# A change to a kernel

A Trainium2 kernel in Tile. Each change is traced through the code before it is run; then its result is given, and at the end why.

## The inputs

From the reference program:

~~~python
D_MODEL = 1024
BATCH = 1
SEQ = 512
DEPTH = 2
GRID_W = 64
CTX_LEN = 256
N_MIXERS = 2
N_ATTN_LAYERS = (DEPTH + 1) // 2
N_SSD_LAYERS = DEPTH // 2
EPS = 1e-6
HEAD_DIM = 64
N_HEADS = D_MODEL // HEAD_DIM
N_KV_HEADS = N_HEADS // 4
GQA_GROUP = N_HEADS // N_KV_HEADS
Q_DIM = N_HEADS * HEAD_DIM
KV_DIM = N_KV_HEADS * HEAD_DIM
QKV_DIM = Q_DIM + 2 * KV_DIM
Q_BLOCK = 128
ROPE_THETA = 10000.0
ROPE_AXIS_DIM = HEAD_DIM // 2
D_INNER = 2 * D_MODEL
SSM_HEAD_DIM = 64
N_SSM_HEADS = D_INNER // SSM_HEAD_DIM
N_SSM_GROUPS = 8
HEADS_PER_GROUP = N_SSM_HEADS // N_SSM_GROUPS
D_STATE = 128
D_CONV = 5
CHUNK = 128
GN = N_SSM_GROUPS * D_STATE
CONV_DIM = D_INNER + 2 * GN
SSD_IN_DIM = D_INNER + CONV_DIM + 2 * N_SSM_HEADS
D_FF = 2816
FFN_CONV = 3
kernel_name = "hybrid_gqa_ssd_prefix_dit_block"
~~~

The reference program's inputs, by name, type and shape:

~~~text
x: float32 [1, 512, 1024]
c: float32 [1, 1024]
ctx: float32 [1, 256, 1024]
c_ctx: float32 [1024]
ada_w: float32 [2, 1024, 6144]
ada_b: float32 [2, 6144]
norm_mix_w: float32 [2, 1024]
norm_ffn_w: float32 [2, 1024]
attn_w_qkv: float32 [1, 1024, 1536]
attn_q_norm: float32 [1, 64]
attn_k_norm: float32 [1, 64]
attn_w_o: float32 [1, 1024, 1024]
ssd_w_in: float32 [1, 1024, 6208]
ssd_conv_w: float32 [1, 5, 4096]
ssd_conv_b: float32 [1, 4096]
ssd_dt_bias_f: float32 [1, 8, 4]
ssd_dt_bias_b: float32 [1, 8, 4]
ssd_a_log_f: float32 [1, 8, 4]
ssd_a_log_b: float32 [1, 8, 4]
ssd_d: float32 [1, 8, 4]
ssd_norm_w: float32 [1, 2048]
ssd_w_out: float32 [1, 2048, 1024]
ffn_w_up: float32 [2, 1024, 5632]
ffn_conv_w: float32 [2, 3, 2816]
ffn_conv_b: float32 [2, 2816]
ffn_w_down: float32 [2, 2816, 1024]
~~~

## The kernel

This version passes the check below. Parts that the changes do not touch are left out, as marked.

~~~python
from contextlib import ExitStack
import numpy as np
import concourse.bass as bass
from concourse import mybir
P = 128
F32 = mybir.dt.float32
F32R = mybir.dt.float32r
AF = mybir.ActivationFunctionType
ALU = mybir.AluOpType
AX = mybir.AxisListType
PSUM = bass.MemoryType.PSUM
D = 1024
KT = D // P
L = 512
C = 256
T = L + C
HD = 64
NH = 16
NKV = 4
FF = 2816
NFT = FF // P
EPS = 1e-6
PC = {}
_n = 0
def _col(name, n):
    global _n
    PC[name] = _n
    _n += n
# ... lines 29 to 45 left out
NPAR = _n
CST_IDENT, CST_BLK, CST_SEL, CST_COS, CST_SIN = 0, 128, 130, 132, 132 + L
NCST = 132 + 2 * L
class Ctx:
    pass
def t3(g, name, dt=F32, n=T):
    return g.t3p.tile([P, n], dt, tag="t3", bufs=g.n3, name=name)
def t4(g, name, dt=F32):
    return g.p.tile([P, 1024], dt, tag="t4", bufs=10, name=name)
def _r(ap):
    return ap.bitcast(F32)
def split(g, src, hi, lo, lo_engine="dve", pin=False):
    nc = g.nc
    keep = g.tc.keep_in_program_order if pin else lambda i: i
    keep(nc.scalar.copy(hi, src))
    eng = nc.vector if lo_engine == "dve" else nc.gpsimd
    keep(eng.tensor_tensor(lo, src, _r(hi), ALU.subtract))
def load_w(g, dram, lo_engine="dve", pin=False):
    st = t4(g, "wst")
    wh = t4(g, "wh", F32R)
    wl = t4(g, "wl", F32R)
    g.nc.sync.dma_start(st, dram)
    split(g, st, wh, wl, lo_engine=lo_engine, pin=pin)
    return wh, wl
def mm3(g, w, outs, first, last):
    wh, wl = w
    mm = g.nc.tensor.matmul
    for out, (ah, al) in outs:
        mm(out, wh, ah, start=first, stop=False)
        mm(out, wh, al, start=False, stop=False)
    for out, (ah, al) in outs:
        mm(out, wl, ah, start=False, stop=last)
def ada(g, src, layer, chunks, m0, nm, big=True):
    nc = g.nc
    cols = nm * len(chunks) * P
    per = (1024 if big else T) // cols
    st = []
    for k0 in range(0, KT, per):
        n = min(per, KT - k0)
        t = t4(g, "wada") if big else t3(g, "wada")
        t = t[:, : n * cols]
        nc.sync.dma_start(t, src[:, k0 * cols : (k0 + n) * cols])
        st += [t[:, k * cols : (k + 1) * cols] for k in range(n)]
    yield 0
    ps = Bank(g, "ps_ada")
    n = cols // 4
    for k in range(KT):
        for j in range(4):
            nc.tensor.matmul(ps[32 * j : 32 * j + 32, 0:n], g.sc32[:, k, :], st[k][:, j * n : (j + 1) * n],
                             start=k == 0, stop=k == KT - 1)
    tr = g.t3p.tile([P, 512], F32, tag="t2", bufs=6, name="ada_tr")[:, 0:n]
    nc.vector.transpose(tr, ps[:, 0:n])
    yield BREAK
    tr = tr.rearrange("p (a m r) -> p a m r", a=len(chunks), r=32)
    for i, ch in enumerate(chunks):
        modulation(g, tr[:, i, :, 0:2], layer, ch, m0, nm)
    yield BREAK
def modulation(g, ps, layer, ch, m0, nm, nv=2):
    nc = g.nc
    c0 = PC[f"adab{layer}"] + ch * KT + m0
    md = g.mod[layer][ch][:, m0 : m0 + nm, :nv]
    nc.vector.tensor_tensor(md, ps, g.par[:, c0 : c0 + nm].unsqueeze(2).broadcast_to([P, nm, nv]), ALU.add)
    if ch in (1, 4):
        n0 = PC[("nmix" if ch == 1 else "nffn") + str(layer)] + m0
        nc.vector.scalar_tensor_tensor(g.moda[layer][ch][:, m0 : m0 + nm, :nv], md, 1.0,
                                       g.par[:, n0 : n0 + nm].unsqueeze(2).broadcast_to([P, nm, nv]),
                                       ALU.add, ALU.mult)
def ada_dve(g):
    nc = g.nc
    cb = g.t3p.tile([P, 2 * D], F32, name="cb")
    nc.sync.dma_start(cb, g.I["cflat"].broadcast_to([P, 2 * D]))
    follow(g, nc.scalar.activation(cb, cb, AF.Silu))
    for layer, ch, nv in [(0, 5, 2)] + [(1, ch, 2 if ch < 2 else 1) for ch in range(6)]:
        md = g.mod[layer][ch]
        for m in range(KT):
            w = g.t3p.tile([P, D], F32, tag="wada", bufs=3, name="wada")
            nc.sync.dma_start(w, g.I["adaT"][(ch + 1 if layer else 0) * KT + m])
            for v in range(nv):
                junk = g.t3p.tile([P, D], F32, tag="junk", bufs=1, name="junk")
# ... lines 125 to 128 left out
BREAK = object()
class Fill:
    def __init__(self):
        self.q, self.cool, self.left = [], {}, 0.0
    def add(self, gen):
        self.q.append(gen)
    def run(self, us):
        self.left = min(self.left, 0.0) + us
        self.cool = {g: n - 1 for g, n in self.cool.items() if n > 1}
        for g in list(self.q):
            while self.left > 0 and g not in self.cool:
                r = next(g, None)
                if r is None:
                    self.q.remove(g)
                    break
                if r is BREAK:
                    self.cool[g] = 3
                    self.left -= 1.0
                else:
                    self.left -= r
    def require(self, gen):
        for _ in gen:
            pass
        if gen in self.q:
            self.q.remove(gen)
    def drain(self):
        for g in self.q:
            for _ in g:
                pass
        self.q = []
def follow(g, bi):
    if g.last_act is not None:
        g.tc.add_manual_dep(bi.ins, g.last_act.ins.name, mybir.DependencyInfo(
            mybir.DependencyClass.NoSync, mybir.DependencyReason.DATA), reason="order of tables")
    g.last_act = bi
def ln_exp(g):
    follow(g, g.nc.scalar.preload_act_table_set("natural_log_exp_and_others"))
def rstd_rows(g, sq, n, cols, width, name, bank):
    nc = g.nc
    c = cols.shape[-1]
    nt = n // P
    ps = bank(f"ss{name}")
    for t in range(nt):
        nc.tensor.matmul(ps[:, t * c : (t + 1) * c], sq[:, t * P : (t + 1) * P], cols, start=True, stop=True)
    small = lambda nm: g.p.tile([P, nt * c], F32, tag="rst", bufs=8, name=nm)
    a, y, u = small("rsa"), small("rsy"), small("rsu")
    nc.vector.tensor_scalar(a, ps[:, : nt * c], 1.0 / width, EPS, ALU.mult, ALU.add)
    for f in ((lambda: nc.scalar.activation(y, a, AF.Ln)), (lambda: nc.scalar.activation(y, y, AF.Exp, scale=-0.5))):
        follow(g, f()) if g.tables else f()
    nc.vector.tensor_tensor(u, y, a, ALU.mult)
    nc.vector.scalar_tensor_tensor(u, y, -0.5, u, ALU.mult, ALU.mult)
    rb = t3(g, f"rb{name}", n=n)
    wide = lambda v: v.unsqueeze(2).broadcast_to([P, nt * c, P // c])
    nc.vector.scalar_tensor_tensor(rb.rearrange("p (a b) -> p a b", b=P // c), wide(u), 1.5, wide(y), ALU.add, ALU.mult)
    yield BREAK
    out = []
    for t0 in range(0, nt, 4):
        pt = bank(f"rsT{name}")
        for t in range(t0, min(nt, t0 + 4)):
            nc.tensor.transpose(pt[:, (t - t0) * P : (t - t0 + 1) * P], rb[:, t * P : (t + 1) * P], g.ident)
        yield (pt, t0 * P, min(n, (t0 + 4) * P))
def parts(x, a=0, b=1 << 30):
    x = x if isinstance(x, list) else [x]
    out, c = [], 0
    for ap in x:
        n = ap.shape[-1]
        lo, hi = max(a, c), min(b, c + n)
        if lo < hi:
            out.append((ap[:, lo - c : hi - c], lo - a, hi - a))
        c += n
    return out
def htiles(g, n, name):
    return tuple(g.p.tile([P, n], F32R, tag=f"h{n}", bufs=16, name=f"{p}{name}") for p in ("hh", "hl"))
def modulated(g, hl, x, rs, a, b, layer, ca, cb, v, m, pool=False):
    nc = g.nc
    n = b - a
    t = t3(g, "ht", n=n)
    for ap, c0, c1 in parts(x[m], a, b):
        nc.vector.scalar_tensor_tensor(t[:, c0:c1], ap, g.moda[layer][ca][:, m, v : v + 1], rs[:, c0:c1],
                                       ALU.mult, ALU.mult)
    bias = g.mod[layer][cb][:, m, v : v + 1]
    hi, lo = (h[:, a:b] for h in hl)
    if pool:
        nc.scalar.activation(t, t, AF.Identity, bias=bias)
        nc.scalar.copy(hi, t)
        nc.gpsimd.tensor_tensor(lo, t, _r(hi), ALU.subtract)
        return
    nc.scalar.activation(hi, t, AF.Identity, bias=bias)
    nc.vector.scalar_tensor_tensor(lo, t, bias, _r(hi), ALU.add, ALU.subtract)
SEGS = {1: [(1, 0, C)], 0: [(0, 0, L // 2), (0, L // 2, L)]}
def ending(streams):
    return [s for i in reversed(range(len(streams))) for s in SEGS[i]]
def S(g, name):
    return g.ps.tile([P, 1024], F32, tag="S", bufs=2, name=name)
def Bank(g, name):
    return g.ps.tile([P, 512], F32, tag="B", bufs=4, name=name)
class Norm:
    def __init__(self, g, layer, ca, cb, streams, name):
        self.g, self.a, self.name, self.streams = g, (layer, ca, cb), name, streams
        self.h = [[htiles(g, n, f"{name}{i}_{m}") for m in range(KT)] for i, (n, v) in enumerate(streams)]
        self.acc = {}
    def sq(self, seg, x, m):
        i, a, b = seg
        nc = self.g.nc
        sq = t3(self.g, f"sq{self.name}", n=b - a)
        for ap, c0, c1 in parts(x[i][m], a, b):
            nc.scalar.activation(sq[:, c0:c1], ap, AF.Square)
        if m in (0, 6):
            self.acc[seg, m] = sq
            return
        acc = self.acc[seg, 6 if m == 7 else 0]
        (nc.vector if m == 7 else nc.gpsimd).tensor_tensor(acc, acc, sq, ALU.add)
        if m == 7:
            nc.vector.tensor_tensor(acc, acc, self.acc[seg, 0], ALU.add)
    def gen(self, seg, x, lag=2):
        i, a, b = seg
        g, nc, n = self.g, self.g.nc, b - a
        for _ in range(lag):
            yield
        rows = rstd_rows(g, self.acc[seg, 6], n, g.ones[:, :1], D, self.name, lambda nm: Bank(g, nm))
        next(rows)
        for _ in range(lag):
            yield
        rs = t3(g, f"rs{self.name}", n=n)
        nc.scalar.copy(rs, next(rows)[0][:, :n])
        for m in range(KT):
            modulated(g, self.h[i][m], x[i], rs, a, b, *self.a, self.streams[i][1], m,
                      pool=m in ((1, 4) if a else (1, 3, 5, 7)))
            yield
def gemm_in(g, tiles, h, off, segs):
    for run in segs:
        for ps, w in tiles:
            for k in range(KT):
                ks = slice(k * P, (k + 1) * P)
                mm3(g, (w[0][:, ks], w[1][:, ks]),
                    [(ps[:, off[i] + a : off[i] + b], tuple(t[:, a:b] for t in h[i][k])) for i, a, b in run],
                    k == 0, k == KT - 1)
                yield
def firsts(g, *units):
    return [load_w(g, u) for u in units]
def first_tiles(g, ws, norm, bg):
    ends = ending(norm.streams)
    tiles = [(S(g, "ps_first"), w) for w in ws]
    for _ in gemm_in(g, tiles, norm.h, (0, L), [[s] for s in ends]):
        next(bg, None)
    for _ in bg:
        pass
    return [ps for ps, _ in tiles]
def attention(g, fill, X, late):
    nc, I = g.nc, g.I
    S64 = slice(0, 64), slice(64, 128)
    Bk, Sb = (lambda name: Bank(g, name)), (lambda name: S(g, name))
    t2 = lambda name, dt=F32: g.t3p.tile([P, 512], dt, tag="t2", bufs=6, name=name)
    g.h = [[htiles(g, n, f"a{i}_{m}") for m in range(KT)] for i, n in enumerate((L, C))]
    hl, hc = g.h
    kn = g.par[:, PC["kn"] : PC["kn"] + 1]
    ET = mybir.EngineType
# ... lines 286 to 289 left out
    slabs = []
    spare = [("pr", 3, 1024)] * 3 + [("acc", 1, 1024)] + [("mrow", 2, T)] * 2 + [("o", 2, T)] * 2
    def slab_tile(name):
        if not spare:
            return t3(g, name, F32R)
        tag, bufs, n = spare.pop(0)
        return g.t3p.tile([P, n], F32R, tag=tag, bufs=bufs, name=name)[:, :W6]
    def slab():
        k = len(slabs)
        slabs.append(None)
        st = t4(g, "wst")[:, :W6]
        nc.sync.dma_start(st, I["wslab"][k])
        yield
        slabs[k] = hi, lo = slab_tile("wsh"), slab_tile("wsl")
        split(g, st, hi, lo, lo_engine="pool" if k < 7 else "dve")
    loads = [slab() for _ in range(KT)]
    xs = [[X[:, m, c0:c1] for m in range(KT)] for c0, c1 in ((0, L), (L, T))]
    next(mods[0])
    next(loads[0])
    nc.sync.dma_start(g.cst, I["cst"][:, :CST_COS])
    for m in range(1, 5):
        next(mods[m])
        next(loads[m])
        if m == 2:
            for a in range(0, KT, 4):
                nc.sync.dma_start(X[:, a : a + 4, L:], I["ctxT"][a * P : (a + 4) * P].rearrange("(k p) t -> p k t", p=P))
    warm = Bk("warm")
    def warmth(n):
        for _ in range(n):
            nc.tensor.matmul(warm[:, :P], g.ones, g.ones, start=True, stop=True)
    warmth(38)
    acc = t3(g, "acc", n=L)
    for m in range(KT):
        sq = t2("sql") if m else acc
# ... lines 324 to 327 left out
    g.qn8 = g.const.tile([P, 1], F32, name="qn8")
    nc.vector.tensor_scalar(g.qn8, g.par[:, PC["qn"] : PC["qn"] + 1], HD ** -0.5, None, ALU.mult)
    e = g.p.tile([P, 2 * KT], F32, name="silu")
    nc.scalar.activation(e, g.cin, AF.Exp, scale=-1.0)
# ... lines 332 to 338 left out
    rsl, _, _ = next(norm)
# ... lines 340 to 346 left out
    def k_step(m, j, out, h):
        ks = slice(j * P, (j + 1) * P)
        mm3(g, tuple(w[:, ks] for w in slabs[m]), [(out, h[m])], m == 0, m == KT - 1)
    for m in range(KT):
# ... lines 351 to 368 left out
        for j in range(6):
            if m + 1 < KT and j == 0:
                next(mods[m + 1])
            k_step(m, j, pl[j], hl)
            if m + 1 < KT:
                if j == 0:
                    next(loads[m + 1], None)
                if j == 0 + 1:
                    next(mods[m + 1])
                    modulated(g, hl[m + 1], xs[0], rsl, 0, L, 0, 1, 0, 0, m + 1)
            if m >= 4 and j == 1:
                for a in (2 * m - 8, 2 * m - 7):
                    modulated(g, hc[a], xs[1], rsc, 0, C, 0, 1, 0, 1, a, pool=True)
    for _ in mods:
        next(_, None)
    man.__exit__(None, None, None)
    nc.sync.dma_start(g.cs, I["cst"][:, CST_COS:])
    raw = [t3(g, f"raw{j}") for j in range(6)]
    for j in range(6):
        nc.scalar.copy(raw[j][:, :L], pl[j])
    wv = []
    vt = [g.t3p.tile([P, NKV * HD], F32, name=f"v{t}") for t in range(T // P)]
    def values():
        for t in range(T // P):
            h, c0 = (hl, t * P) if t < 4 else (hc, t * P - L)
            ps = Bk("ps_v")
            for k in range(KT):
                w = tuple(w[:, (k % 4) * 256 : (k % 4 + 1) * 256] for w in wv[k // 4])
                ah, al = (a[:, c0 : c0 + P] for a in h[k])
                for i, (s, mv) in enumerate(((ah, w[0]), (ah, w[1]), (al, w[0]))):
                    nc.tensor.matmul(ps[:, :256], s, mv, start=k == 0 and i == 0, stop=k == KT - 1 and i == 2)
                yield 0.32
            nc.scalar.copy(vt[t], ps[:, :256])
    def normed(qs, gain, eng):
        sq = t3(g, "qsq")
        nc.scalar.activation(sq, qs, AF.Square)
        nc.scalar.activation(qs, qs, AF.Identity, scale=gain)
        sw = t2("qsw")
        for b in range(4):
            nc.sync.dma_start(sw[32 * (b ^ 1) : 32 * (b ^ 1) + 32], qs[32 * b : 32 * b + 32, :L])
        eng.tensor_tensor(qs[:, :L], qs[:, :L], g.cos, ALU.mult)
        eng.tensor_tensor(sw, sw, g.sin, ALU.mult)
        eng.tensor_tensor(qs[:, :L], qs[:, :L], sw, ALU.add)
        for r in rstd_rows(g, sq, T, g.blk, HD, "q", Bk):
            if r is not BREAK:
                pt, c0, c1 = r
                nc.vector.tensor_tensor(qs[:, c0:c1], qs[:, c0:c1], pt[:, : c1 - c0], ALU.mult)
            yield BREAK
    k2 = {}
    def keys(j, qs, eng):
        yield from normed(qs, kn, eng)
        nat = t3(g, f"kh{j}", F32R), t3(g, f"kl{j}", F32R)
        swp = t3(g, f"khs{j}", F32R), t3(g, f"kls{j}", F32R)
        split(g, qs, *nat)
        for a, b in zip(swp, nat):
            for e in range(2):
                nc.sync.dma_start(_r(a)[S64[e]], _r(b)[S64[1 - e]])
        k2[2 * j], k2[2 * j + 1] = (nat, swp), (swp, nat)
        yield 0
    qprep = {}
    qraw = {p: raw[j] for p, j in ((0, 1), (1, 2), (2, 4), (3, 5))}
    def qproj(p):
        st = t4(g, "wst")
        nc.sync.dma_start(st, I["wq"][p - 4])
        yield
        w = t4(g, "wh", F32R), t4(g, "wl", F32R)
        split(g, st, *w, lo_engine="pool")
        yield
        qs = qraw[p] = t3(g, "qs")
        for h, c0, n in ((hc, L, C), (hl, 0, L)):
            ps = Bk("ps_q")
            for k in range(KT):
                ks = slice(k * P, (k + 1) * P)
                mm3(g, (w[0][:, ks], w[1][:, ks]), [(ps[:, :n], h[k])], k == 0, k == KT - 1)
                yield 3 * n / 2400
            nc.scalar.copy(qs[:, c0 : c0 + n], ps[:, :n])
    def queries(p, eng):
        qs = qraw[p]
        yield from normed(qs, g.qn8, eng)
        qprep[p] = t3(g, "qh", F32R), t3(g, "ql", F32R)
        split(g, qs, *qprep[p])
        yield 0
    onesr = g.const.tile([P, P], F32R, name="onesr")
    nc.scalar.copy(onesr, g.ones)
    id2 = g.const.tile([P, HD], F32, name="id2")
    for h in S64:
        nc.gpsimd.tensor_copy(id2[h], g.ident[h, h])
    small = lambda name, dt=F32: g.p.tile([P, 2, T // P], dt, tag="mx", bufs=4, name=name)
    class Pair:
        def __init__(self, p):
            self.p, self.kv = p, p // 2
            self.todo = []
        def maxima(self):
            qh, kh = qprep[self.p][0], [h for h, _ in k2[self.kv]]
            lat, ctx, mz = small("ma"), small("mb"), small("mz")
            def scores(ts, k0, n, out):
                ps = Sb("ps_m")
                for i, t in enumerate(ts):
                    for e in range(2):
                        nc.tensor.matmul(ps[:, 512 * e + n * i : 512 * e + n * i + n], qh[S64[e], t * P : (t + 1) * P],
                                         kh[e][S64[e], k0 : k0 + n], start=True, stop=True)
                nc.vector.reduce_max(out[:, :, ts[0] : ts[-1] + 1], ps.rearrange("p (e t k) -> p e t k", e=2, k=n),
                                     axis=AX.X, negate=True)
            scores((4, 5), L, C, lat)
            nc.vector.tensor_copy(ctx[:, :, 4:], lat[:, :, 4:])
            yield
            for t in (0, 2):
                scores((t,), 0, L, lat)
                yield
                scores((t + 1,), 0, L, lat)
                yield
                scores((t, t + 1), L, C, ctx)
                if t:
                    for e in range(2):
                        for h in range(2):
                            nc.vector.tensor_tensor(mz.rearrange("p h t -> p t h")[S64[e], :, h], lat[S64[h], e],
                                                    ctx[S64[h], e], ALU.min)
                    self.diag = g.t3p.tile([P, T], F32R, tag="mrow", bufs=2, name=f"diag{self.p}")
                    v = self.diag.rearrange("p (t h q) -> p t h q", h=2, q=64)
                    for h in range(2):
                        nc.vector.tensor_tensor(v[:, :, h], id2.unsqueeze(1).broadcast_to([P, T // P, 64]),
                                                mz[:, h].unsqueeze(2).broadcast_to([P, T // P, 64]), ALU.mult)
                yield
        def steps(self):
            (qh, ql), kk = qprep[self.p], k2[self.kv]
            po = acc = None
            o = g.t3p.tile([P, T], F32, tag="o", bufs=2, name=f"o{self.p}")
            def values(po, pr, t, off, n, first, last):
                v = vt[t][:, self.kv * HD : (self.kv + 1) * HD]
                for e in range(2):
                    nc.tensor.matmul(po[S64[e], :n], v, pr[:, 512 * e + off : 512 * e + off + n], start=first, stop=last)
            def final(po, ps, acc, out):
                n = out.shape[-1]
                for e in range(2):
                    nc.tensor.matmul(ps[S64[e], :n], g.ones[:, :HD], acc[:, n * e : n * e + n], start=True, stop=True)
                y, u = t2("y")[:, :n], t2("u")[:, :n]
                nc.scalar.activation(y, ps, AF.Ln)
                nc.scalar.activation(y, y, AF.Exp, scale=-1.0)
                nc.vector.tensor_tensor(out, po, y, ALU.mult)
                nc.vector.scalar_tensor_tensor(u, ps, -1.0, y, ALU.mult, ALU.mult)
                nc.vector.scalar_tensor_tensor(out, u, 2.0, out, ALU.add, ALU.mult)
            def later_lat(po, pr, t, acc):
                values(po, pr, t, 0, L, t == 0, t == 5)
                if t == 5:
                    final(po, Bk("ps_sum"), acc, o[:, :L])
            def later_ctx(pr, acc):
                pc = Bk("ps_oc")
                for t in range(2):
                    values(pc, pr, 4 + t, C * t, C, t == 0, t == 1)
                final(pc[:, :C], pc[:, C:], acc, o[:, L:])
                if self.p < 6:
                    nc.sync.dma_start(odram[self.p], o)
            prev = None
            for t in range(7):
                ps, pr = Sb("ps_s"), g.t3p.tile([P, 1024], F32, tag="pr", bufs=3, name="pr")
                for q0, n, k0, off in (((0, L, t * P, 0),) if t < 6 else ((L, C, L, 0), (L, C, L + P, C))):
                    q, k = slice(q0, q0 + n), slice(k0, k0 + P)
                    outs = [ps[:, 512 * e + off : 512 * e + off + n] for e in range(2)]
                    for i, (a, b) in enumerate(((0, qh), (1, qh), (0, ql))):
                        for e in range(2):
                            nc.tensor.matmul(outs[e], kk[e][a][S64[e], k], b[S64[e], q], start=i == 0, stop=False)
                    for e in range(2):
                        nc.tensor.matmul(outs[e], onesr[S64[e]], self.diag[S64[e], q], start=False, stop=True)
                nc.scalar.activation(pr, ps, AF.Exp)
                if t == 0:
                    po = Bk("ps_o")
                elif t == 1:
                    acc = g.t3p.tile([P, 1024], F32, tag="acc", bufs=1, name="acc")
                    nc.vector.tensor_tensor(acc, prev, pr, ALU.add)
                elif t < 6:
                    nc.vector.tensor_tensor(acc, acc, pr, ALU.add)
                else:
                    acc = t2("accc")
                    halves = pr.rearrange("p (e k q) -> p e k q", e=2, k=2)
                    nc.vector.tensor_tensor(acc.rearrange("p (e q) -> p e q", e=2), halves[:, :, 0], halves[:, :, 1], ALU.add)
                prev = pr
                yield (lambda t=t, pr=pr, po=po, acc=acc: later_lat(po, pr, t, acc)) if t < 6 else (
                    lambda pr=pr, acc=acc: later_ctx(pr, acc))
            g.o.append(o)
    early = [keys(0, raw[0], nc.vector), queries(0, nc.vector)]
    for n, j in enumerate((0, 1, 2, 4, 5, 3)):
        ps = Bk("ps_c")
        for k in range(KT):
            k_step(k, j, ps[:, :C], hc)
        nc.scalar.copy(raw[j][:, L:], ps[:, :C])
        if n in (1, 3):
            wv.append(load_w(g, I["wv"][len(wv)], pin=True))
        for i in {1: "k", 2: "q", 3: "kk", 4: "qqk", 5: "q"}.get(n, ""):
            next(early[i == "q"])
    vals = values()
    for gen in early:
        for _ in gen:
            next(vals)
            next(vals)
    qgen = {p: queries(p, nc.gpsimd) for p in range(1, 8)}
    kgen = keys(1, raw[3], nc.gpsimd)
    g.oT = []
    odram = [g.dp.tile([P, T], F32, name=f"odram{p}") for p in range(6)]
    def osplit(p):
        hl_, hc_ = htiles(g, L, f"ol{p}"), htiles(g, C, f"oc{p}")
        o = g.o[p]
        if p < 6:
            o = t3(g, f"od{p}")
            nc.sync.dma_start(o, odram[p])
        split(g, o[:, :L], *hl_)
        split(g, o[:, L:T], *hc_)
        g.oT.append((hl_, hc_))
    adas, fill.q = list(fill.q), []
    items = [adas.pop(0) if o == "a" else qproj(int(o)) for o in "a4a567aaaa"]
    tails = []
    def stream():
        for it in items[:2]:
            next(it)
        yield
        for i, it in enumerate(items):
            if i + 2 < len(items):
                next(items[i + 2])
            if i + 1 < len(items) and i + 1 in (1, 3, 4, 5):
                next(items[i + 1])
            if i in (1, 3, 4, 5):
                yield from it
            else:
                next(it)
                tails.append([2, it])
                yield 1.95
    def spread(us):
        nonlocal owed
        for e in list(tails):
            e[0] -= 1
            if e[0] == 0:
                for _ in e[1]:
                    pass
                tails.remove(e)
        owed += us
        while owed > 0:
            r = next(side, None)
            if r is None:
                return
            owed -= r
    owed, side = 0.0, stream()
    prep = {0: qgen[3], 1: kgen, 2: qgen[4], 3: qgen[5], 4: qgen[6], 5: qgen[7]}
    g.o = []
    pairs = [Pair(p) for p in range(NH // 2)]
    m = pairs[0].maxima()
    for i, _ in enumerate(vals):
        if i % 5 == 2:
            next(m, None)
        if i % 6 == 5:
            next(qgen[1], None)
        if i in (12, 26, 30, 34):
            next(qgen[2], None)
        if i == 20:
            next(side)
    for gen in (m, qgen[1], qgen[2]):
        for _ in gen:
            pass
    late_step = None
    for p in range(NH // 2):
        m = iter(())
        if p < 7:
            m = pairs[p + 1].maxima()
        if p == 6:
            for _ in side:
                pass
            for _, gen in tails:
                for _ in gen:
                    pass
        for t, todo in enumerate(pairs[p].steps()):
            next(m, None)
            if late_step:
                late_step()
            late_step = todo
            if t == 0:
                if p == 6:
                    for i in range(5):
                        osplit(i)
                    late()
            if p == 7 and t == 3:
                osplit(5)
                osplit(6)
            if p < 6:
                if t in (0, 3, 4, 5):
                    next(prep[p])
                if t == 6:
                    for _ in prep[p]:
                        pass
                spread(1.04)
            else:
                fill.run(2.9)
    late_step()
    osplit(7)
def down(g, ws, acts, gate, streams, x, order, norm=None, ms=range(KT), side=iter(())):
    nc = g.nc
    bg = iter(())
    for group in order:
        for m in ms:
            cols = slice(m * P, (m + 1) * P)
            ps = [(i, a, b, Bank(g, f"ps_d{i}")[:, : b - a]) for i, a, b in group]
            for i, a, b, o in ps:
                for k, (wh, wl) in enumerate(ws):
                    mm3(g, (wh[:, cols], wl[:, cols]), [(o, tuple(t[:, a:b] for t in acts[k][i]))],
                        k == 0, k == len(ws) - 1)
            for i, a, b, o in ps:
                for ap, c0, c1 in parts(x[i][m], a, b):
                    v = streams[i][1]
                    nc.vector.scalar_tensor_tensor(ap, o[:, c0:c1], gate[:, m, v : v + 1], ap, ALU.mult, ALU.add)
                if norm:
                    norm.sq((i, a, b), x, m)
            next(bg, None)
            next(side, None)
        if norm:
            for _ in bg:
                pass
            bg = norm.gen(group[0], x, 2)
    return bg
def ffn(g, layer, streams, x, h, first, nxt=None, side=iter(()), after=()):
    nc, I = g.nc, g.I
    ns = len(streams)
    tot = sum(n for n, _ in streams)
    off = [0, L]
# ... lines 689 to 691 left out
    def gemm(t):
        if t % NFT == 0:
            ps = first[t // NFT]
        else:
            w = load_w(g, I["wup"][layer, t])
            if t % NFT == 1:
                out = []
                for i in range(ns):
                    ps = Bank(g, "ps_up1")
                    for _ in gemm_in(g, [(ps, w)], h, (0, 0), [[s] for s in whole[0] if s[0] == i]):
                        pass
                    out.append((ps, [i]))
                return [(ps[:, : streams[i][0]], off[i], off[i] + streams[i][0], i) for ps, (i,) in out]
            ps = S(g, "ps_up")
            for _ in gemm_in(g, [(ps, w)], h, off, [[s] for s in whole[0]]):
                pass
        return [(ps[:, :tot], 0, tot, None)]
    def up(f):
        pg = gemm(f)
        cv = t3(g, "cv", n=tot)
        w0, w1, w2 = (c[:, f : f + 1] for c in cw)
        for ps, a, b, _ in pg:
# ... lines 714 to 721 left out
        for _ in range(some):
            next(side, None)
        pu = gemm(NFT + f)
        for _ in range(some):
            next(side, None)
        hd = t3(g, "hd", n=tot)
        for ps, a, b, _ in pu:
            nc.vector.tensor_tensor(hd[:, a:b], cv[:, a:b], ps, ALU.mult)
        hi, lo = t3(g, "hdh", F32R, n=tot), t3(g, "hdl", F32R, n=tot)
# ... lines 731 to 737 left out
    acts, pend, wf = {}, None, []
    def flush(fs, order, norm=None, after=None):
        ws = [load_w(g, I["wdown"][layer, f * P : (f + 1) * P]) for f in fs]
        if after:
            wf.extend(firsts(g, *after))
        return down(g, ws, [acts.pop(f) for f in fs], gate, streams, x, order, norm, side=side)
    for fs in segs:
# ... lines 745 to 749 left out
    for _ in side:
# ... lines 751 to 754 left out
def ssd(g, x, norm, wf, bg, close):
    nc, I, tc = g.nc, g.I, g.tc
# ... lines 757 to 760 left out
    pool = lambda n, **k: ph.enter_context(tc.tile_pool(name=n, bufs=1, **k))
    dp = pool("dram", space=bass.MemoryType.DRAM)
    xd = dp.tile([D, L], F32, name="xd")
# ... lines 764 to 767 left out
    TW = L + 2 + C
    t3 = lambda g, nm, dt=F32: g.t3p.tile([P, TW], dt, tag="t3", bufs=g.n3, name=nm)
    t2 = lambda nm, dt=F32, n=512: g.t3p.tile([P, n], dt, tag="t2", bufs=39, name=nm)
    small = lambda nm, shape: g.t3p.tile(shape, F32, name=nm)
    tok = lambda t: slice(t * P + (2 if t >= 4 else 0), (t + 1) * P + (2 if t >= 4 else 0))
    def gemm(w, streams):
        ps = S(g, "ps_in")
        for _ in gemm_in(g, [(ps, w)], h, (0, L), [[(i, 0, (L, C)[i])] for i in streams]):
            pass
        return ps
    H2 = 64
    ps = ps_dt
# ... lines 780 to 782 left out
    TH = T // 2
# ... lines 784 to 786 left out
        hs, src = slice(i * H2, (i + 1) * H2), ps[i * H2 : (i + 1) * H2, i * TH : (i + 1) * TH]
        nc.scalar.activation(e[hs], src, AF.Abs, bias=par("dtb", 0)[hs])
        nc.scalar.activation(dt[hs], src, AF.Relu, bias=par("dtb", 0)[hs])
    follow(g, nc.scalar.activation(e, e, AF.Exp, scale=-1.0))
# ... lines 791 to 809 left out
    ad, ead = dp.tile([H2, L], F32, name="ad"), dp.tile([H2, L], F32, name="ead")
    for dst, src in ((ad, acs), (ead, la)):
# ... lines 812 to 818 left out
    late = []
    def conv(ps, j, both, cv):
# ... lines 821 to 827 left out
        for tap in (0, 1, 3, 4):
            i = nc.vector.scalar_tensor_tensor(cv, raw[:, tap : tap + n], par(f"sw{tap}", j), cv, ALU.mult, ALU.add)
            while late:
                g.tc.add_manual_dep(i.ins, late.pop().ins.name, mybir.DependencyInfo(
# ... lines 832 to 836 left out
    def inproj(gi):
        G = Group()
# ... lines 839 to 844 left out
        for name, i, st in (("B", 2, (1, 0)), ("C", 3, (0,))):
# ... lines 846 to 858 left out
    acc = [None]
    def core(gi, G):
        xt = g.t3p.tile([P, nt, 256], F32, tag="xt", bufs=1, name="xt")
        for t0, t1 in ((0, 2), (2, 4), (4, nt)):
# ... lines 863 to 870 left out
        for t0, t1 in ((0, 4), (4, nt)):
# ... lines 872 to 874 left out
            nc.scalar.copy(Bt[:, t0 * P : t1 * P], pt[:, : (t1 - t0) * P])
        def weighted(d, t0, t1):
            w = t3(g, "xw")[:, : (t1 - t0) * 256].rearrange("p (t r q) -> p t r q", r=4, q=HD)
            h0 = d * 32 + 4 * gi
            nc.vector.tensor_tensor(w, xt[:, t0:t1].rearrange("p t (r q) -> p t r q", q=HD),
                                    dw[:, t0:t1, h0 : h0 + 4].unsqueeze(3).broadcast_to([P, t1 - t0, 4, HD]), ALU.mult)
            return {t: w[:, t - t0].rearrange("p r q -> p (r q)") for t in range(t0, t1)}
        st = []
# ... lines 883 to 909 left out
        W = []
        for r in range(4):
            hd = 4 * gi + r
            E = []
# ... lines 914 to 935 left out
        for pr in range(2):
# ... lines 937 to 1016 left out
    xn = [[g.p.tile([P, C], F32, tag="h256", bufs=16, name=f"x{m}{i}") for i in range(2)] for m in range(KT)]
# ... lines 1018 to 1021 left out
    def ysplit():
        j = len(ys)
        w = par("snw", j)
        hi, lo = htiles(g, L, f"y{j}") if j < 8 else (t2("yh", F32R), t2("yl", F32R))
        nc.scalar.activation(hi, gated[j], AF.Identity, scale=w)
        nc.vector.scalar_tensor_tensor(lo, gated[j], w, _r(hi), ALU.mult, ALU.subtract)
        ys.append((hi, lo))
    gate = g.mod[1][2]
    rs = t2("rsy")
    def add_out(m, ps, a, b):
        t = t2("wot")
        nc.vector.scalar_tensor_tensor(t[:, a:b], ps, gate[:, m, 0:1], rs[:, a:b], ALU.mult, ALU.mult)
        for ap, c0, c1 in parts(xn[m], a, b):
            nc.vector.tensor_tensor(ap, ap, t[:, a + c0 : a + c1], ALU.add)
    po = [S(g, "ps_wo") for _ in range(2)]
    pm = [po[i // 2][:, (i % 2) * 512 : (i % 2) * 512 + L] for i in range(4)]
    def m_tile(m, ws, ps, a, b, ks, bg=iter(())):
        for k in ks:
            c0 = (k % 8) * P
            mm3(g, tuple(w[:, c0 : c0 + P] for w in ws[k // 8]), [(ps, tuple(t[:, a:b] for t in ys[k]))],
                k == 0, k == 15)
            if k % 2:
                next(bg, None)
# ... lines 1045 to 1065 left out
    for m in range(4):
        for seg in SEGS[0]:
            nxt.sq(seg, [xn], m)
    for m in (4, 5):
        if m > 4:
            ws, ps = wm(m), Bank(g, "ps_wo")
            m_tile(m, ws, ps, 0, L, range(16))
        add_out(m, ps, 0, L)
        for seg in SEGS[0]:
            nxt.sq(seg, [xn], m)
    wt = [wm(m) for m in (6, 7)]
    wf = firsts(g, I["wup"][1, 0], I["wup"][1, NFT])
    bg = iter(())
    for seg in SEGS[0]:
        _, a, b = seg
        for m in (6, 7):
            ps = Bank(g, "ps_wo")[:, : b - a]
            m_tile(m, wt[m - 6], ps, a, b, range(16), bg)
            add_out(m, ps, a, b)
            nxt.sq(seg, [xn], m)
        for _ in bg:
            pass
        bg = nxt.gen(seg, [xn], 2 if a == 0 else 4)
    first = first_tiles(g, wf, nxt, bg)
    ph.close()
    return [xn], nxt, first
def body(nc, tc, I, out, dbg=None):
    g = Ctx()
    g.nc, g.tc, g.I = nc, tc, I
    g.last_act, g.tables = None, False
    es = ExitStack()
    pool = lambda n, st=es, **k: st.enter_context(tc.tile_pool(name=n, bufs=1, **k))
    g.const, g.p = pool("const"), pool("p")
    g.ps = g.t3p = None
    phx, pha = ExitStack(), ExitStack()
    X = pool("x", phx).tile([P, KT, T], F32, name="X")
    g.t3p, g.n3 = pool("pa", pha), 18
    g.dp = pool("adram", pha, space=bass.MemoryType.DRAM)
    g.ps = pool("ps", space=PSUM)
    cst = g.cst = g.const.tile([P, CST_COS], F32, name="cst")
    g.cs = g.t3p.tile([P, 2 * L], F32, name="cs")
    g.cos, g.sin = g.cs[:, :L], g.cs[:, L:]
    g.par = g.const.tile([P, NPAR], F32, name="par")
    for m in range(0, KT, 2):
        nc.sync.dma_start(X[:, m : m + 2, :L], I["xT"][m * P : (m + 2) * P].rearrange("(k p) t -> p k t", p=P))
    nc.sync.dma_start(g.par, I["par"])
    g.ident, g.blk, g.sel = (cst[:, a:b] for a, b in
                             ((CST_IDENT, CST_IDENT + P), (CST_BLK, CST_BLK + 2), (CST_SEL, CST_SEL + 2)))
    g.ones = g.const.tile([P, P], F32, name="ones")
    nc.vector.memset(g.ones, 1.0)
    g.sc32 = g.const.tile([P, KT, 32], F32, name="sc32")
    nc.vector.memset(g.sc32, 0.0)
    tc.keep_in_program_order(nc.scalar.preload_act_table_set("natural_log_exp_and_others"))
    g.cin = g.par[:, PC["cc"] : PC["cc"] + 2 * KT]
    g.mod = [[g.const.tile([P, KT, 2], F32, name=f"mod{i}{c}") for c in range(6)] for i in range(2)]
    g.moda = [{c: g.const.tile([P, KT, 2], F32, name=f"moda{i}{c}") for c in (1, 4)} for i in range(2)]
    fill = Fill()
    for i in range(6):
        fill.add(ada(g, I["adaB"][i], 0, (2 + i // 2,), 4 * (i % 2), 4))
    streams = [(L, 0), (C, 1)]
    x = [[X[:, m, a:b] for m in range(KT)] for a, b in ((0, L), (L, T))]
    def project(fs):
        ws = [load_w(g, I["w_o"][f * P : (f + 1) * P]) for f in fs]
        yield 0
        for i in range(2):
            for m in range(KT):
                down(g, ws, [g.oT[f] for f in fs], g.mod[0][2], streams, x, [[(i, 0, streams[i][0])]], ms=[m])
                yield 3 * len(fs) * streams[i][0] / 2400
    def late():
        for fs in ((0, 1, 2), (3, 4), (5, 6, 7))[:-1]:
            fill.add(project(fs))
    attention(g, fill, X, late)
    fill.drain()
    g.tables = True
    nrm = Norm(g, 0, 4, 3, streams, "f0")
    ws = [load_w(g, I["w_o"][f * P : (f + 1) * P]) for f in ((0, 1, 2), (3, 4), (5, 6, 7))[-1]]
    wf = firsts(g, I["wup"][0, 0], I["wup"][0, NFT])
    bg = down(g, ws, [g.oT[f] for f in ((0, 1, 2), (3, 4), (5, 6, 7))[-1]], g.mod[0][2], streams, x, [[s] for s in ending(streams)], nrm)
    first = first_tiles(g, wf, nrm, bg)
    pha.close()
    phf = ExitStack()
    g.t3p, g.n3 = pool("pf", phf), 24
    def dump():
        for m in range(KT):
            for i in range(2):
                nc.sync.dma_start(out[m * P : (m + 1) * P, i * L : i * L + streams[i][0]], x[i][m])
        return phf.close(), phx.close(), es.close()
    if dbg and dbg.get("stage") == 1:
        return dump()
    nxt = Norm(g, 1, 1, 0, streams, "s")
    bg, wf = ffn(g, 0, streams, x, nrm.h, first, nxt, ada_dve(g), (I["wdt"], I["win"][0]))
    if dbg and dbg.get("stage") == 2:
        return dump()
    def close():
        phf.close()
        phx.close()
    x, nrm, first = ssd(g, x, nxt, wf, bg, close)
    phf = ExitStack()
    g.t3p, g.n3 = pool("pg", phf), 24
    if not (dbg and dbg.get("stage") == 3):
        ffn(g, 1, [(L, 0)], x, nrm.h, first)
    for m in range(KT):
        for ap, c0, c1 in parts(x[0][m]):
            nc.sync.dma_start(out[m * P : (m + 1) * P, c0:c1], ap)
    phf.close()
    es.close()
def host(inputs):
    f = {k: np.asarray(v) for k, v in inputs.items()}
    ct = np.ascontiguousarray
    def tilesM(w):
        return ct(w.reshape(KT, P, -1, P).transpose(2, 1, 0, 3)).reshape(-1, P, KT * P)
    par = np.zeros((P, NPAR), np.float32)
    def put(name, v):
        v = np.ascontiguousarray(v).reshape(-1, P).T
        par[:, PC[name] : PC[name] + v.shape[1]] = v
# ... lines 1181 to 1192 left out
    for nm, key in (("alog", "ssd_a_log"), ("dtb", "ssd_dt_bias")):
        par[:, PC[nm]] = np.tile(np.concatenate([f[key + "_f"][0].reshape(-1), f[key + "_b"][0].reshape(-1)]), 2)
# ... lines 1195 to 1201 left out
    par[:, PC["qn"]] = np.tile(f["attn_q_norm"][0][perm], 2)
    par[:, PC["kn"]] = np.tile(f["attn_k_norm"][0][perm], 2)
# ... lines 1204 to 1219 left out
    cst[:, CST_COS : CST_COS + L] = np.tile(cos, (4, 1))
# ... lines 1221 to 1239 left out
def kernel(**inputs):
# ... lines 1241 to 1245 left out
    aps = {
        k[3:]: nc.dram_tensor(k, a.shape, mybir.dt.from_np(a.dtype), kind="ExternalInput").ap()
        for k, a in arrays.items()
    }
    out = nc.dram_tensor("out_dram", (D, L), F32, kind="ExternalOutput").ap()
# ... lines 1251 to 1255 left out
~~~

## The check

Each version is built for the chip and then run in the instruction-level simulator with its race detector on. The run must end, and the outputs must be finite and agree with the reference within bounds. A version can fail by a data race, a semaphore race, a deadlock, NaN or inf, wrong values, a read of memory that it has not written, or a refusal by the build. The simulator fills memory that was never written with NaN and refuses most reads of bytes that still belong to an earlier tile. Tile gives a tile its slot at its first write; tiles of one tag take their slots in the order in which the code first writes them, while other ready work may be reordered; a deadlock over slots is found when the kernel is built.

## Change 1, to the kernel above

~~~diff
--- before.py
+++ after.py
@@ -57,9 +57,10 @@
 def split(g, src, hi, lo, lo_engine="dve", pin=False):
     nc = g.nc
     keep = g.tc.keep_in_program_order if pin else lambda i: i
-    keep(nc.scalar.copy(hi, src))
+    cast = keep(nc.scalar.copy(hi, src))
     eng = nc.vector if lo_engine == "dve" else nc.gpsimd
     keep(eng.tensor_tensor(lo, src, _r(hi), ALU.subtract))
+    return cast
 def load_w(g, dram, lo_engine="dve", pin=False):
     st = t4(g, "wst")
     wh = t4(g, "wh", F32R)
@@ -161,6 +162,9 @@
         g.tc.add_manual_dep(bi.ins, g.last_act.ins.name, mybir.DependencyInfo(
             mybir.DependencyClass.NoSync, mybir.DependencyReason.DATA), reason="order of tables")
     g.last_act = bi
+def behind(g, bi, other):
+    g.tc.add_manual_dep(bi.ins, other.ins.name, mybir.DependencyInfo(
+        mybir.DependencyClass.NoSync, mybir.DependencyReason.DATA), reason="kept behind")
 def ln_exp(g):
     follow(g, g.nc.scalar.preload_act_table_set("natural_log_exp_and_others"))
 def rstd_rows(g, sq, n, cols, width, name, bank):
@@ -177,15 +181,20 @@
         follow(g, f()) if g.tables else f()
     nc.vector.tensor_tensor(u, y, a, ALU.mult)
     nc.vector.scalar_tensor_tensor(u, y, -0.5, u, ALU.mult, ALU.mult)
-    rb = t3(g, f"rb{name}", n=n)
-    wide = lambda v: v.unsqueeze(2).broadcast_to([P, nt * c, P // c])
-    nc.vector.scalar_tensor_tensor(rb.rearrange("p (a b) -> p a b", b=P // c), wide(u), 1.5, wide(y), ALU.add, ALU.mult)
+    if c == 1:
+        nc.vector.scalar_tensor_tensor(a, u, 1.5, y, ALU.add, ALU.mult)
+        root = lambda t: a[:, t : t + 1].broadcast_to([P, P])
+    else:
+        rb = t3(g, f"rb{name}", n=n)
+        wide = lambda v: v.unsqueeze(2).broadcast_to([P, nt * c, P // c])
+        nc.vector.scalar_tensor_tensor(rb.rearrange("p (a b) -> p a b", b=P // c), wide(u), 1.5, wide(y),
+                                       ALU.add, ALU.mult)
+        root = lambda t: rb[:, t * P : (t + 1) * P]
     yield BREAK
-    out = []
     for t0 in range(0, nt, 4):
         pt = bank(f"rsT{name}")
         for t in range(t0, min(nt, t0 + 4)):
-            nc.tensor.transpose(pt[:, (t - t0) * P : (t - t0 + 1) * P], rb[:, t * P : (t + 1) * P], g.ident)
+            nc.tensor.transpose(pt[:, (t - t0) * P : (t - t0 + 1) * P], root(t), g.ident)
         yield (pt, t0 * P, min(n, (t0 + 4) * P))
 def parts(x, a=0, b=1 << 30):
     x = x if isinstance(x, list) else [x]
@@ -237,9 +246,9 @@
             self.acc[seg, m] = sq
             return
         acc = self.acc[seg, 6 if m == 7 else 0]
-        (nc.vector if m == 7 else nc.gpsimd).tensor_tensor(acc, acc, sq, ALU.add)
         if m == 7:
             nc.vector.tensor_tensor(acc, acc, self.acc[seg, 0], ALU.add)
+        (nc.vector if m == 7 else nc.gpsimd).tensor_tensor(acc, acc, sq, ALU.add)
     def gen(self, seg, x, lag=2):
         i, a, b = seg
         g, nc, n = self.g, self.g.nc, b - a
@@ -249,8 +258,7 @@
         next(rows)
         for _ in range(lag):
             yield
-        rs = t3(g, f"rs{self.name}", n=n)
-        nc.scalar.copy(rs, next(rows)[0][:, :n])
+        rs = next(rows)[0][:, :n]
         for m in range(KT):
             modulated(g, self.h[i][m], x[i], rs, a, b, *self.a, self.streams[i][1], m,
                       pool=m in ((1, 4) if a else (1, 3, 5, 7)))
@@ -427,14 +435,17 @@
         yield 0
     qprep = {}
     qraw = {p: raw[j] for p, j in ((0, 1), (1, 2), (2, 4), (3, 5))}
+    exps = []
     def qproj(p):
         st = t4(g, "wst")
         nc.sync.dma_start(st, I["wq"][p - 4])
         yield
         w = t4(g, "wh", F32R), t4(g, "wl", F32R)
-        split(g, st, *w, lo_engine="pool")
+        cast = split(g, st, *w, lo_engine="pool")
+        if exps:
+            behind(g, cast, exps[-1])
         yield
-        qs = qraw[p] = t3(g, "qs")
+        qs = t3(g, "qs")
         for h, c0, n in ((hc, L, C), (hl, 0, L)):
             ps = Bk("ps_q")
             for k in range(KT):
@@ -442,6 +453,7 @@
                 mm3(g, (w[0][:, ks], w[1][:, ks]), [(ps[:, :n], h[k])], k == 0, k == KT - 1)
                 yield 3 * n / 2400
             nc.scalar.copy(qs[:, c0 : c0 + n], ps[:, :n])
+        qraw[p] = qs
     def queries(p, eng):
         qs = qraw[p]
         yield from normed(qs, g.qn8, eng)
@@ -529,7 +541,7 @@
                             nc.tensor.matmul(outs[e], kk[e][a][S64[e], k], b[S64[e], q], start=i == 0, stop=False)
                     for e in range(2):
                         nc.tensor.matmul(outs[e], onesr[S64[e]], self.diag[S64[e], q], start=False, stop=True)
-                nc.scalar.activation(pr, ps, AF.Exp)
+                exps.append(nc.scalar.activation(pr, ps, AF.Exp))
                 if t == 0:
                     po = Bk("ps_o")
                 elif t == 1:
@@ -564,12 +576,13 @@
     kgen = keys(1, raw[3], nc.gpsimd)
     g.oT = []
     odram = [g.dp.tile([P, T], F32, name=f"odram{p}") for p in range(6)]
+    od, wos = {}, []
+    def ofetch(p):
+        od[p] = t3(g, f"od{p}")
+        nc.sync.dma_start(od[p], odram[p])
     def osplit(p):
         hl_, hc_ = htiles(g, L, f"ol{p}"), htiles(g, C, f"oc{p}")
-        o = g.o[p]
-        if p < 6:
-            o = t3(g, f"od{p}")
-            nc.sync.dma_start(o, odram[p])
+        o = od.pop(p) if p < 6 else g.o[p]
         split(g, o[:, :L], *hl_)
         split(g, o[:, L:T], *hc_)
         g.oT.append((hl_, hc_))
@@ -583,7 +596,7 @@
         for i, it in enumerate(items):
             if i + 2 < len(items):
                 next(items[i + 2])
-            if i + 1 < len(items) and i + 1 in (1, 3, 4, 5):
+            if i + 1 in (3, 4, 5):
                 next(items[i + 1])
             if i in (1, 3, 4, 5):
                 yield from it
@@ -617,8 +630,10 @@
             next(qgen[1], None)
         if i in (12, 26, 30, 34):
             next(qgen[2], None)
-        if i == 20:
+        if i == 16:
             next(side)
+        if i == 30:
+            next(items[1])
     for gen in (m, qgen[1], qgen[2]):
         for _ in gen:
             pass
@@ -627,34 +642,45 @@
         m = iter(())
         if p < 7:
             m = pairs[p + 1].maxima()
-        if p == 6:
-            for _ in side:
-                pass
-            for _, gen in tails:
-                for _ in gen:
-                    pass
         for t, todo in enumerate(pairs[p].steps()):
             next(m, None)
             if late_step:
                 late_step()
             late_step = todo
-            if t == 0:
-                if p == 6:
-                    for i in range(5):
-                        osplit(i)
-                    late()
-            if p == 7 and t == 3:
-                osplit(5)
-                osplit(6)
             if p < 6:
                 if t in (0, 3, 4, 5):
                     next(prep[p])
                 if t == 6:
                     for _ in prep[p]:
                         pass
-                spread(1.04)
+                    if p == 5:
+                        ofetch(0)
+                spread(1.04 if p < 5 else 0.62)
+                continue
+            if p == 6 and t < 5:
+                if t < 4:
+                    ofetch(t + 1)
+                osplit(t)
+                wos.append(load_w(g, I["w_o"][t * P : (t + 1) * P]))
+            if p == 6 and t == 2:
+                late(wos[:3], (0, 1, 2))
+            if p == 6 and t == 4:
+                late(wos[3:], (3, 4))
+            if p == 7 and t == 2:
+                ofetch(5)
+            if p == 7 and t == 3:
+                osplit(5)
+                osplit(6)
+            if p == 6 and t < 3:
+                spread(0.62)
+                if t == 2:
+                    for _ in side:
+                        pass
+                    for _, gen in tails:
+                        for _ in gen:
+                            pass
             else:
-                fill.run(2.9)
+                fill.run(3.5)
     late_step()
     osplit(7)
 def down(g, ws, acts, gate, streams, x, order, norm=None, ms=range(KT), side=iter(())):
@@ -1124,16 +1150,13 @@
         fill.add(ada(g, I["adaB"][i], 0, (2 + i // 2,), 4 * (i % 2), 4))
     streams = [(L, 0), (C, 1)]
     x = [[X[:, m, a:b] for m in range(KT)] for a, b in ((0, L), (L, T))]
-    def project(fs):
-        ws = [load_w(g, I["w_o"][f * P : (f + 1) * P]) for f in fs]
-        yield 0
+    def project(fs, ws):
         for i in range(2):
             for m in range(KT):
                 down(g, ws, [g.oT[f] for f in fs], g.mod[0][2], streams, x, [[(i, 0, streams[i][0])]], ms=[m])
                 yield 3 * len(fs) * streams[i][0] / 2400
-    def late():
-        for fs in ((0, 1, 2), (3, 4), (5, 6, 7))[:-1]:
-            fill.add(project(fs))
+    def late(ws, fs):
+        fill.add(project(fs, ws))
     attention(g, fill, X, late)
     fill.drain()
     g.tables = True
~~~

### Trace

1. The hunks in order.
   - `split` returns its ACT cast.
   - New `behind` adds a NoSync edge.
   - `rstd_rows` with `c == 1` puts the root into `a` (tag "rst", 8 slots) and transposes a zero-step view of it. `rb` is gone on that path.
   - `Norm.sq` swaps two adds at `m == 7`.
   - `Norm.gen` keeps `rs` in the PSUM tile (tag "B", 4 slots).
   - `qproj` ties its cast to `exps[-1]` and sets `qraw[p]` last.
   - `ofetch` is cut out of `osplit` (tag "t3", DRAM `odram`).
   - In `stream` and the `vals` loop, item 1's second step moves to `i == 30` and `next(side)` to 16.
   - The pair loop drains `side` later, loads `w_o` in five `load_w` calls (tag "t4", 10 slots), and calls `late` twice.
   - `project` takes `ws`.

2. `split` and `behind`. With `pin=False` the lambda hands back the instruction; with pin the result is unused by `load_w`. Both ends of the edge, `nc.scalar.copy` and `nc.scalar.activation`, run on ScalarE, whose queue the Trainium skill calls strict FIFO, so NoSync is enough. The edge points to an exp traced earlier. The first call, at `i == 30`, finds `exps` empty and `if exps:` skips it.

3. `rstd_rows`, c = 1, n = 256: `a`, `y`, `u` are [128, 2]. The DVE write `a = (u + 1.5) * y` follows the readers of the old `a` (Ln and `u = y*a`), and Tile orders that WAR. `root(t)` is `[128,1]` broadcast to [128,128], so the operand has in row r the value `a[r]` in every column before transposing; out[i, j] = a[j], the same as from the materialised `rb`. The operand is fp32 SBUF with partitions on dim 0 and step 0 in the free dim. The Trainium skill's operand page describes later dims as plain element steps, and nothing printed makes step 0 a build error; a small uncertainty remains. For c = 2 the old code stands.

4. Lifetime of `a`: it now lasts to the transposes. Three tiles per norm and 8 slots let two norms overlap; a third would wait at most for the DVE write of `a`, the last reader of an earlier `y` and `u`. No edge comes back.

5. `Norm.sq`: at m = 7, acc[6] += acc[0], then += sq. acc[0] holds squares 0 to 5 (m = 1..5 on Pool), acc[6] holds 6. The sum is unchanged up to rounding.

6. `rs` in PSUM. Does GpSimd touch it? In `modulated`, the only reader is `nc.vector.scalar_tensor_tensor(t, ap, scalar, rs[...])` with `ap` in SBUF: one PSUM input, which the Trainium skill's PSUM page allows. The Pool branch reads `t` and `hi`, both SBUF. The bank belongs to one tile, which TensorE writes and VectorE then reads, and Tile serializes the two engines' accesses to a bank within a tile.

7. Could holding it starve "B"? During the next segment's `down`, one bank is held, leaving three for `ps_d`. Each of those is freed by a DVE add into x that does not depend on `modulated`. The `t` writes that free `rs` need t3 slots, freed as h is made. For latent h512, the m ≥ 5 tiles wait on the `down` matmuls that release `oT`; those need only the other banks. No cycle.

8. Budget of the stream. Items cost a = 1.95 and q = 8·0.32 + 8·0.64 = 7.68. Cumulative ends: a 1.95, q4 9.63, a 11.58, q5 19.26, q6 26.94, q7 34.62, then 36.57, 38.52, 40.47, 42.42. Spread totals: pair 1 ends at 14.56, pair 2 at 21.84, pair 3 at 29.12, pair 4 at 36.40, pair 5 at 40.74. `qraw[4]` is read first at p = 2 (14.56 > 9.63), `qraw[5]` at p = 3 (21.84 > 19.26), 6 at p = 4 (29.12 > 26.94), 7 at p = 5 (36.40 > 34.62). The late assignment raises no KeyError.

9. The bare `yield` in `stream` returns None, but `next(side)` at `i == 16` eats it. `values` yields 6·8 = 48 times. The two early generators have four yields each, all eight used by the "k"/"q" table, so `vals` is untouched and i reaches 47; 16 and 30 are both met. `items[1]` has its DMA at 16, its split at 30, and `yield from` at i = 1 resumes at the matmuls. Items 3, 4, 5 keep their second step.

10. "t4" at `i == 30`: two `wv` pairs (4), four `wada`, `st`, `wh` make 10; `wl` is an eleventh. It waits for the `values` matmuls to release `wv`. Those need `vt`, "B" and `wv`, never `wl`. Other ready work may pass it, so this closes.

11. Item 9's matmuls are emitted at p = 5, t = 6 (40.74 > 40.47), so no `wada` load follows the `w_o` loads. Its tail runs at p = 6, t = 1. The last h512 and h256 reader among the old h, `qproj(7)`, ended at p = 4, so `osplit(0)` finds releases coming.

12. `w_o` loads at p = 6, t = 0..4. At t = 4: `wh0..3`, `wl0..3` are 8, `st4` 9, `wh4` 10, `wl4` 11. Does that lock? `wl4` reads `st4`, so it must wait for pair 0..2 of weights, held until `project((0,1,2))` ends. That generator's matmuls read `oT[0..2]` and wos 0..2 only. `Fill.run` exhausts it before `project((3,4))`, so its "B" tiles come earlier in code order than any that depend on `wl4`. No t4 tile is first written between. Its DVE adds are ready work that may pass `wl4`. The graph has no cycle.

13. DRAM fetches. `odram[4]` is written by the late step at p = 5, t = 0 and fetched at p = 6, t = 3. `odram[5]` is written at p = 6, t = 0 and fetched at p = 7, t = 2, before `osplit(5)` at t = 3. `ofetch(0)` at p = 5, t = 6 precedes `osplit(0)`. Each `od.pop(p)` has its entry. `g.o[6]` was appended when pair 6 ended, and its context half at p = 7, t = 0.

14. `late(wos[:3], ...)` at t = 2 comes after `osplit(2)`; `late(wos[3:], (3, 4))` at t = 4 after `osplit(4)`. The first `fill.run` is at t = 3, and `mod[0][2]` was finished by the first two ada items. All of `oT` is in order 0..7.

15. Weighing: names, producers and indices agree, and t3 loses users. The riskiest new access is `wl4` as the eleventh t4 tile, closed by the in-order exhaustion of `project((0,1,2))`, which needs nothing from it. Next comes the zero-step transpose, step 3, where only a build refusal is conceivable. Line ranges of `attention` and `ssd` that are left out could hold other users of `rstd_rows`; the printed lines give no fault. The forecast is a pass.

Verdict before the run: it passes the check (chance of passing: 80 in 100).

### Result

The version passed the check. It also gave the right result on a Trainium2 chip.

## Why change 1 passed

A near version read memory that it had not written, or went out of bounds:

~~~text
RuntimeError: Attempt to read data for sbuf tensor qs_2342 (id: 322) accessed memory that's potentially conflicting with
  - qs_1616 (line 52, 
~~~

From that version to this one:

~~~diff
--- before.py
+++ after.py
@@ -446,5 +446,5 @@
             behind(g, cast, exps[-1])
         yield
-        qs = qraw[p] = t3(g, "qs")
+        qs = t3(g, "qs")
         for h, c0, n in ((hc, L, C), (hl, 0, L)):
             ps = Bk("ps_q")
@@ -454,4 +454,5 @@
                 yield 3 * n / 2400
             nc.scalar.copy(qs[:, c0 : c0 + n], ps[:, :n])
+        qraw[p] = qs
     def queries(p, eng):
         qs = qraw[p]
@@ -655,5 +656,5 @@
                     if p == 5:
                         ofetch(0)
-                spread(0.94)
+                spread(1.04 if p < 5 else 0.62)
                 continue
             if p == 6 and t < 5:
@@ -672,5 +673,5 @@
                 osplit(6)
             if p == 6 and t < 3:
-                spread(1.3)
+                spread(0.62)
                 if t == 2:
                     for _ in side:
~~~

The place most easily broken is the hand-over from `qproj` to `queries`, which is ordered only by how much work `spread` has pulled when the code is emitted. On its own, Tile makes a read of a tile wait only for writes of that tile already emitted.

Stream costs end at 9.63, 19.26, 26.94 and 34.62 for `qproj(4)` to `qproj(7)`. The final `nc.scalar.copy` comes one `next` after the last yield, so the pulled total must exceed those. With `spread(1.04 if p < 5 else 0.62)` the totals at `next(prep[p])`, p = 2 to 5, are 14.56, 21.84, 29.12 and 36.40. All are past.

In the near version 0.94 gives 6.58 per pair: 13.16, 19.74, then 26.32. The eighth latent yield of `qproj(6)` is taken (26.30 < 26.32), but the copy is not. `qs = qraw[p] = t3(g, "qs")` had already published the tile, so `normed` read columns 0 to 512 still holding an older `qs`. That fits `qs_2342` against `qs_1616`; pair 6 is the likely one, since the message names no pair.

The rule is in the code and the message. Moving `qraw[p] = qs` after the copies would turn such a shortfall into a KeyError (not run); the rate is what prevents it.

The trace in hindsight. The forecast was right. Step 8 decided it: it compared each item's cumulative cost with the spread total at the first read of `qraw`, the same count that the near version fails at pair 6. Recounted margins are 4.93, 2.58, 2.18 and 1.78. The pass settles two open doubts of this version: the build accepts the zero-step transpose operand of step 3, and the eleventh `t4` tile of step 12 does not deadlock. Step 2 needed no assumption about what `keep_in_program_order` returns, since `load_w` does not use the result. Step 15 left unseen users of `rstd_rows` open; the pass leaves no fault there.

To carry over. When a change retunes how fast a side generator is pulled, add up its yields to the emission of the last write, one `next` past the last yield, and compare that with the total pulled at each consumer's first read.
